# A change to a kernel

A Trainium2 kernel in Tile for eight cores. Each change is traced through the code before it is run; then its result is given, and at the end why.

## The inputs

From the reference program:

~~~python
D_MODEL = 1024
BATCH = 1
SEQ = 256
DEPTH = 2
MEM_LEN = 256
EPS = 1e-6
MIX_WIDTH = D_MODEL
GROUP_WIDTH = MIX_WIDTH // 4
GLA_HEADS = 4
GLA_DV = GROUP_WIDTH // GLA_HEADS
GLA_DK = GLA_DV // 2
GLA_RANK = 16
GLA_TAU = 16.0
GLA_CHUNK = 64
POOL_WINDOWS = (2, 4, 8, 16)
POOL_GROUPS = len(POOL_WINDOWS)
POOL_CG = GROUP_WIDTH // POOL_GROUPS
DSA_HEADS = 4
DSA_DH = GROUP_WIDTH // DSA_HEADS
IDX_HEADS = 8
IDX_DIM = 32
DSA_TOPK_MAX = 256
DSA_QBLOCK = 128
SGU_GROUPS = 4
SGU_CHUNK = 128
SGU_CG = GROUP_WIDTH // SGU_GROUPS
REL_BUCKETS = 32
REL_MAX_DIST = 128
XA_HEADS = 4
XA_DH = 64
D_FF = 2816
N_EXPERTS = 8
TOP_K = 2
D_FF_EXPERT = 3584
IN_SPLITS = (
    GLA_HEADS * GLA_DK, GLA_HEADS * GLA_DK, GROUP_WIDTH, GROUP_WIDTH, GLA_RANK,
    GROUP_WIDTH,
    GROUP_WIDTH, GROUP_WIDTH, GROUP_WIDTH, IDX_HEADS * IDX_DIM, IDX_DIM, IDX_HEADS,
    2 * GROUP_WIDTH,
)
IN_WIDTH = sum(IN_SPLITS)
kernel_name = 'hybrid_parallel_group_block'
F32 = jnp.float32
~~~

The reference program's inputs, by name, type and shape, before any split over the cores:

~~~text
x: bfloat16 [1, 256, 1024]
mem: bfloat16 [1, 256, 1024]
rel_bias: bfloat16 [32, 4]
final_norm: bfloat16 [1024]
norm_mix: bfloat16 [2, 1024]
w_in: bfloat16 [2, 1024, 2616]
gla_wa2: bfloat16 [2, 16, 128]
gla_ba: bfloat16 [2, 128]
gla_norm: bfloat16 [2, 256]
pool_w: bfloat16 [2, 4, 64, 64]
pool_b: bfloat16 [2, 4, 64]
pool_scale: bfloat16 [2, 256]
sgu_ln_g: bfloat16 [2, 256]
sgu_ln_b: bfloat16 [2, 256]
sgu_w: bfloat16 [2, 4, 128, 128]
sgu_b: bfloat16 [2, 4, 128]
w_out: bfloat16 [2, 1024, 1024]
norm_xa: bfloat16 [2, 1024]
norm_mem: bfloat16 [2, 1024]
xa_wq: bfloat16 [2, 1024, 256]
xa_wkv: bfloat16 [2, 1024, 512]
xa_wo: bfloat16 [2, 256, 1024]
norm_ffn: bfloat16 [2, 1024]
ffn_w1: bfloat16 [1, 1024, 2816]
ffn_w3: bfloat16 [1, 1024, 2816]
ffn_w2: bfloat16 [1, 2816, 1024]
router: bfloat16 [1, 1024, 8]
moe_w1: bfloat16 [1, 8, 1024, 3584]
moe_w3: bfloat16 [1, 8, 1024, 3584]
moe_w2: bfloat16 [1, 8, 3584, 1024]
~~~

## The kernel

This version passes the check below. Parts that the changes do not touch are left out, as marked.

~~~python
import math
import numpy as np
import ml_dtypes
import concourse.bass as bass
from concourse import mybir
from concourse.kernels.custom_comms.mesh import (
    tile_mesh_allgather_device,
    tile_mesh_alltoall_device,
    tile_mesh_reducescatter_device,
)
G8 = [list(range(8))]
BF = mybir.dt.bfloat16
F16 = mybir.dt.float16
F32 = mybir.dt.float32
AF = mybir.ActivationFunctionType
OP = mybir.AluOpType
# ... lines 17 to 57 left out
def _pool_band():
    out = np.zeros((8, 128, 2, 128), np.float32)
    for pid in range(8):
        hf, g = pid // 4, pid % 4
        win = (2, 4, 8, 16)[g]
        for i in range(128):
            t = hf * 128 + i
            cnt = min(t + 1, win)
            for s in range(max(0, t - win + 1), t + 1):
# ... lines 67 to 69 left out
def kernel(tc, ins, outs):
# ... lines 71 to 74 left out
    anti = np.fliplr(ident).copy()
# ... lines 76 to 80 left out
    c_bf = nc.inline_tensor(cb.astype(bfn), name="c_bf")
# ... lines 82 to 84 left out
    c_f = nc.inline_tensor(np.concatenate([ident, smask, iota1], axis=1), name="c_f")
# ... lines 86 to 96 left out
    def mkpool(**kw):
        p = tc.tile_pool(**kw)
        pools.append(p)
        return p.__enter__()
    cp = mkpool(name="cp", bufs=1)
    wp = mkpool(name="wp", bufs=1)
    ap = mkpool(name="ap", bufs=1)
    pp = mkpool(name="pp", bufs=8, space=bass.MemoryType.PSUM)
    def ps(name="ps", dt=F32, cols=512, parts=128):
        return pp.tile([128, 512 if dt == F32 else 1024], dt, name=name, tag="b")
# ... lines 107 to 178 stand in the diff
    band = cp.tile([128, 2, 128], BF, name="band")
    nc.sync.dma_start(out=band[:], in_=c_band[bass.ds(pid_s, 1), :, :].rearrange("o p (a t) -> p (o a) t", a=2))
    oh = cp.tile([33, 512], BF, name="oh")
    nc.scalar.dma_start(out=oh[:], in_=c_oh[:, :])
    rb = cp.tile([33, 1], BF, name="rb")
    nc.vector.memset(rb[:], 1.0)
    nc.scalar.dma_start(out=rb[0:32, :], in_=ins["rel_bias"][:, :])
    wa2 = cp.tile([128, 2, 32], BF, name="wa2")
    nc.scalar.dma_start(out=wa2[32:48, :, :], in_=ins["gla_wa2"].rearrange("l r c -> r l c"))
    prm = cp.tile([128, 16], BF, name="prm")
    nc.vector.memset(prm[:], 0.0)
    colw = dict(ba=0, gnorm=2, pb=4, pscale=6)
    nc.scalar.dma_start(out=prm[0:32, 0:2], in_=ins["gla_ba"].rearrange("l c -> c l"))
    nc.scalar.dma_start(out=prm[0:64, 2:4], in_=ins["gla_norm"].rearrange("l c -> c l"))
    nc.scalar.dma_start(out=prm[64:128, 4:6], in_=ins["pool_b"].rearrange("l o c -> c (l o)"))
    nc.scalar.dma_start(out=prm[64:128, 6:8], in_=ins["pool_scale"].rearrange("l c -> c l"))
    prf = cp.tile([128, 16], F32, name="prf")
    nc.vector.tensor_copy(prf[:], prm[:])
    plw = cp.tile([64, 2, 64], BF, name="plw")
    nc.scalar.dma_start(out=plw[:], in_=ins["pool_w"].rearrange("l o c d -> c (l o) d"))
    lng = cp.tile([128, 2, 64], BF, name="lng")
    lnb = cp.tile([128, 2, 64], BF, name="lnb")
    nc.scalar.dma_start(out=lng[:], in_=ins["sgu_ln_g"].rearrange("l c -> (l c)").partition_broadcast(128).rearrange("p (l c) -> p l c", l=2))
    nc.scalar.dma_start(out=lnb[:], in_=ins["sgu_ln_b"].rearrange("l c -> (l c)").partition_broadcast(128).rearrange("p (l c) -> p l c", l=2))
    sgw = cp.tile([128, 2, 128], BF, name="sgw")
    nc.scalar.dma_start(out=sgw[:], in_=ins["sgu_w"].rearrange("l o t s -> t (l o) s"))
    sgb = cp.tile([1, 2, 128], BF, name="sgb")
    nc.scalar.dma_start(out=sgb[:], in_=ins["sgu_b"].rearrange("l o t -> o l t"))
    wkv = cp.tile([128, 2, 8, 64], BF, name="wkv")
    nc.scalar.dma_start(out=wkv[:], in_=ins["xa_wkv"].rearrange("l (k p) c -> p l k c", p=128))
    rtb = cp.tile([128, 8, 8], BF, name="rtb")
# ... lines 210 to 261 stand in the diff
        for l in range(2):
            nc.gpsimd.tensor_tensor(out=wg[:, l], in0=wkv[:, l], in1=bc(gains["norm_mem"][:, l, :].unsqueeze(2), [128, 8, 64]), op=OP.mult)
        for l in range(2):
            p = ps("kvk")
            for k in range(8):
                nc.tensor.matmul(p[0:64, 0:256], wg[:, l, k, :], mn_all[:, :, k, :], start=k == 0, stop=k == 7)
            nc.scalar.copy(kv_k[:, l, :], p[0:64, 0:256])
# ... lines 269 to 272 left out
            nc.scalar.copy(kv_v[:, l].rearrange("p a c -> p (a c)"), p[:, 0:128])
        kA = cp.tile([64, 8, 512], F16, name="kA")
        vA = cp.tile([128, 8, 256], F16, name="vA")
        tile_mesh_allgather_device(tc, kA[:], kv_k[:].rearrange("p l m -> p (l m)"), "R p f -> S p R f", replica_groups=G8)
        tile_mesh_allgather_device(tc, vA[:], kv_v[:].rearrange("p l a c -> p (l a c)"), "R p f -> S p R f", replica_groups=G8)
        return kA, vA
    Tb = cp.tile([128, 256], BF, name="Tb")
    def bias_prep():
        p = ps("bias")
        nc.tensor.matmul(p[0:1, 0:512], rb[0:33, :], oh[0:33, :], start=True, stop=True)
        bv = cp.tile([1, 512], BF, name="bv")
        nc.scalar.copy(bv[:], p[0:1, 0:512])
        nc.sync.dma_start(out=bias_dram[:].unsqueeze(0), in_=bv[:])
        nc.sync.dma_start(out=Tb[:, 0:128], in_=bass.AP(bias_dram, 128, [[1, 128], [1, 128]]))
        nc.sync.dma_start(out=Tb[:, 128:256], in_=bass.AP(bias_dram, (1 - hf_s) * 256, [[1, 128], [1, 128]]))
    sgT = cp.tile([128, 2, 128], BF, name="sgT")
    def sgu_prep():
        for l in range(2):
            p = ps("sgt", BF)
            nc.tensor.transpose(p[:, 0:128], sgw[:, l, :], I_b)
            nc.vector.tensor_tensor(out=sgT[:, l, :], in0=p[:, 0:128], in1=TRIU, op=OP.mult)
    m1 = ins["moe_w1"][0, 0].rearrange("(k p) f -> p k f", p=128)
    m3 = ins["moe_w3"][0, 0].rearrange("(k p) f -> p k f", p=128)
# ... lines 296 to 304 stand in the diff
            t = wp.tile([128, 8, 256], BF, name=f"mp{len(wtiles)}", tag=f"mp{len(wtiles)}")
            pace(nc.sync.dma_start(out=t[:], in_=src[:, :, 256 * i : 256 * i + 256]), after)
            wtiles.append(t[:])
    def prefetch_area(tag, n, after=None):
        big = wp.tile([128, n, 8, 256], BF, name="ma_" + tag, tag=tag)
        for j in range(n):
            src, i = pieces[len(wtiles)]
            pace(nc.sync.dma_start(out=big[:, j], in_=src[:, :, 256 * i : 256 * i + 256]), after)
            wtiles.append(big[:, j])
# ... lines 314 to 320 stand in the diff
            for k in range(8):
                if full:
                    nc.tensor.matmul(p[0:n, 0:256], win[:, k, c0 : c0 + n], hno[:, :, k, :], start=k == 0, stop=k == 7)
                else:
                    nc.tensor.matmul(p[0:n, 0:128], win[:, k, c0 : c0 + n], hh(k), start=k == 0, stop=k == 7)
            return p
        kiT = ap.tile([128, 256], F16, name="kiT")
        p = wst(128, 128, True)
        nc.scalar.copy(kiT[:], p[:, 0:256])
        qiT = ap.tile([128, 2, 128], F16, name="qiT")
        for j in range(2):
            p = wst(512 + 128 * j, 128, False)
# ... lines 333 to 341 stand in the diff
        dts = []
        for i in range(4):
            p = ps("dots")
            for j in range(2):
                nc.tensor.matmul(p[:, 256 * j : 256 * j + 256], qiT[32 * i : 32 * i + 32, j, :], kiT[32 * i : 32 * i + 32, :], start=True, stop=True)
# ... lines 347 to 353 stand in the diff
        z3 = ap.tile([128, 128], F16, name="z3")
        p = wst(256, 128, False)
        nc.scalar.copy(z3[:], p[:, 0:128])
        zt = ap.tile([128, 2, 192], F16, name="zt")
# ... lines 358 to 372 stand in the diff
        st = ap.tile([128, 6], F32, name="st")
        nc.vector.bn_stats(out=st[:], in_=gv[:])
        mv = ap.tile([128, 2], F32, name="mv")
        nc.vector.bn_aggr(out=mv[:], in_=st[:])
        rs = ap.tile([128, 1], F32, name="rs")
        act(rs[:], mv[:, 1:2], AF.Ln, bias=epsc[:])
        act(rs[:], rs[:], AF.Exp, scale=-0.5)
        vn = ap.tile([128, 64], F32, name="vn")
        nc.vector.tensor_scalar(out=vn[:], in0=gv[:, bass.ds(g_v * 64, 64)], scalar1=mv[:, 0:1], scalar2=rs[:], op0=OP.subtract, op1=OP.mult)
        nc.gpsimd.tensor_tensor(out=vn[:], in0=vn[:], in1=lng[:, l, :], op=OP.mult)
        vnb = ap.tile([128, 64], F16, name="vnb")
        nc.gpsimd.tensor_tensor(out=vnb[:], in0=vn[:], in1=lnb[:, l, :], op=OP.add)
        oo = ap.tile([128, 2, 4, 2, 32], F16, name="oo")
        def dst(rows, m, c=0):
            return oo[rows, c, :, m, :]
        def as4(a):
            return a.rearrange("p (s t) -> p s t", s=4)
# ... lines 390 to 392 left out
        pTs = ap.tile([64, 128], F16, name="pTs")
        nc.scalar.copy(pTs[:], pw[0:64, 0:128])
        py = ps("pooly")
        nc.tensor.matmul(py[64:128, 0:128], plw[:, l, :], pTs[:], start=True, stop=True)
        nc.vector.tensor_scalar(out=dst(slice(64, 128), 0), in0=as4(py[64:128, 0:128]), scalar1=prf[64:128, 4 + l : 5 + l], scalar2=prf[64:128, 6 + l : 7 + l], op0=OP.add, op1=OP.mult)
        pm = ps("sgum")
        nc.tensor.matmul(pm[64:128, 0:128], vnb[:], sgT[:, l, :], start=True, stop=False)
        nc.tensor.matmul(pm[64:128, 0:128], ONE[0:1, 0:64], sgb[:, l, :], start=False, stop=True)
        nc.vector.tensor_tensor(out=dst(slice(64, 128), 1), in0=as4(pm[64:128, 0:128]), in1=as4(gu[64:128, :]), op=OP.mult)
# ... lines 402 to 404 left out
        act(ab[:], pl[0:32, 0:256], AF.Abs, bias=prf[0:32, l : l + 1])
        act(ab[:], ab[:], AF.Exp, scale=-1.0)
        act(ab[:], ab[:], AF.Ln, bias=ONEc[0:32, :])
        la = ap.tile([32, 256], F32, name="la", tag="la")
        nc.vector.tensor_scalar(out=la[:], in0=pl[0:32, 0:256], scalar1=prf[0:32, l : l + 1], scalar2=0.0, op0=OP.add, op1=OP.min)
        nc.vector.tensor_tensor(out=la[:], in0=la[:], in1=ab[:], op=OP.subtract)
        cs = ap.tile([32, 256], F32, name="cs", tag="cs")
        nc.vector.tensor_tensor_scan(out=cs[:], data0=SMASK[0:32, :], data1=la[:], initial=0.0, op0=OP.mult, op1=OP.add)
        eb = ap.tile([32, 256], F32, name="eb")
        act(eb[:], cs[:], AF.Exp, scale=1.0 / 16)
        enb = ap.tile([32, 256], F32, name="enb")
        act(enb[:], cs[:], AF.Exp, scale=-1.0 / 16)
        qt = ap.tile([32, 128], BF, name="qt")
        nc.vector.scalar_tensor_tensor(out=qt[:], in0=z3[0:32, :], scalar=32.0 ** -0.5, in1=eb[:, 0:128], op0=OP.mult, op1=OP.mult)
        kt = ap.tile([32, 256], F32, name="kt")
        nc.vector.tensor_tensor(out=kt[:], in0=z1[0:32, :], in1=enb[:], op=OP.mult)
# ... lines 421 to 429 left out
        nc.scalar.copy(kdt[:].rearrange("p a c -> p (a c)"), pkd[:, 0:64])
# ... lines 431 to 436 left out
        nc.scalar.copy(s1[:], pkvA[0:32, 0:64])
        nc.vector.scalar_tensor_tensor(out=s1[:], in0=s1[:], scalar=eb[:, 255:256], in1=pkvB[0:32, 0:64], op0=OP.mult, op1=OP.add)
        sa = ap.tile([32, 64], F16, name="sa")
        nc.vector.tensor_scalar(out=sa[:], in0=s1[:], scalar1=HF[0:32, :], scalar2=1.0, op0=OP.mult, op1=OP.mult)
        sb = ap.tile([32, 64], F16, name="sb")
        nc.vector.scalar_tensor_tensor(out=sb[:], in0=sa[:], scalar=eb[:, 63:64], in1=pkvA[0:32, 64:128], op0=OP.mult, op1=OP.add)
        pat = ps("att")
        nc.tensor.matmul(pat[:, 0:128], kth[:], qt[:], start=True, stop=True)
        att = ap.tile([128, 128], F16, name="att")
        nc.vector.tensor_tensor(out=att[:], in0=pat[:, 0:128], in1=BLK, op=OP.mult)
# ... lines 447 to 450 left out
        osq = ap.tile([64, 128], F16, name="osq")
        act(osq[:], po[0:64, 0:128], AF.Square)
        pms = ps("glams")
        nc.tensor.matmul(pms[0:64, 0:128], ONE[0:64, 0:64], osq[:], start=True, stop=True)
        orr = ap.tile([64, 128], F32, name="orr")
        act(orr[:], pms[0:64, 0:128], AF.Ln, bias=epsc[0:64, :], scale=1.0 / 64)
        act(orr[:], orr[:], AF.Exp, scale=-0.5)
        nc.vector.tensor_tensor(out=orr[:], in0=orr[:], in1=gs[:], op=OP.mult)
        nc.vector.tensor_tensor(out=dst(slice(0, 64), 0), in0=as4(po[0:64, 0:128]), in1=as4(orr[:]), op=OP.mult)
        m8 = ap.tile([128, 8], F32, name="m8")
        cur = sc
        for r in range(8):
            nc.vector.max(out=m8[:], in_=cur[:])
            nc.vector.match_replace(out=scw[:], in_to_replace=m8[:], in_values=cur[:], imm_value=-3e30)
            cur = scw
        pen = ap.tile([128, 256], F32, name="pen", tag="cs")
        nc.vector.tensor_scalar(out=pen[:], in0=scw[:], scalar1=-2e30, scalar2=-240000.0, op0=OP.is_gt, op1=OP.mult)
# ... lines 468 to 471 left out
        nc.vector.tensor_tensor(out=lm[:], in0=plg[:, 0:256], in1=pen[:], op=OP.add)
        prob = softmax(lm[:])
        pT = ps("pT", F16)
        for a in range(2):
            nc.tensor.transpose(pT[:, 128 * a : 128 * a + 128], prob[:, 128 * a : 128 * a + 128], I_h[:])
        pTs2 = ap.tile([128, 2, 128], F16, name="pTs2")
        nc.vector.tensor_copy(pTs2[:].rearrange("p a c -> p (a c)"), pT[:, 0:256])
# ... lines 479 to 486 stand in the diff
        nc.vector.tensor_reduce(out=mx[:], in_=lg, axis=AX.X, op=OP.max)
        nc.vector.tensor_scalar(out=mx[:], in0=mx[:], scalar1=-0.125, scalar2=1.0, op0=OP.mult, op1=OP.mult)
        e = ap.tile([128, 256], F32, name="sm_e", tag="ab")
        sm = ap.tile([128, 1], F32, name="sm_s", bufs=2)
        act(e[:], lg, AF.Exp, bias=mx[:], scale=0.125, accum_out=sm[:])
        nc.vector.reciprocal(out=sm[:], in_=sm[:])
        prob = ap.tile([128, 256], F16, name="sm_p", bufs=1)
        nc.vector.tensor_scalar(out=prob[:], in0=e[:], scalar1=sm[:], scalar2=1.0, op0=OP.mult, op1=OP.mult)
        return prob
    def out_proj(oo, wout):
# ... lines 497 to 503 stand in the diff
            for g in range(4):
                for m in range(2):
                    nc.tensor.matmul(p[:, 32 * c : 32 * c + 32], wout[:, g, m, 128 * c : 128 * c + 128], osel[:, g, m, :], start=n == 0, stop=n == 7)
                    n += 1
        return nc.vector.tensor_tensor(out=hT[:].rearrange("p k t -> p (k t)"), in0=hT[:].rearrange("p k t -> p (k t)"), in1=p[:, 0:256], op=OP.add)
    def cross(l, xw, kA, vA):
        wq, wo = xw
        hq = rms(hT, gains["norm_xa"][:, l, :], "hn_xa")
        p = ps("xq")
        for h in range(4):
            for k in range(8):
                nc.tensor.matmul(p[0:64, 32 * h : 32 * h + 32], wq[:, k, 64 * h : 64 * h + 64], hq[:, k, :], start=k == 0, stop=k == 7)
        qs = ap.tile([64, 128], F16, name="xqs")
        nc.scalar.copy(qs[:], p[0:64, 0:128])
        plg = ps("xlg")
        for h in range(4):
            nc.tensor.matmul(plg[32 * h : 32 * h + 32, 0:256], qs[:, 32 * h : 32 * h + 32], kA[:, h, 256 * l : 256 * l + 256], start=True, stop=True, tile_position=(0, 32 * h))
        prob = softmax(plg[:, 0:256])
        pT = ps("xpT", F16)
        for a in range(2):
            nc.tensor.transpose(pT[:, 128 * a : 128 * a + 128], prob[:, 128 * a : 128 * a + 128], I_h[:])
        pTs = ap.tile([128, 2, 128], F16, name="xpTs")
        nc.vector.tensor_copy(pTs[:].rearrange("p a c -> p (a c)"), pT[:, 0:256])
        po = ps("xo")
        for h in range(4):
            r = slice(64 * (h % 2), 64 * (h % 2) + 64)
            c = slice(32 * (h // 2), 32 * (h // 2) + 32)
            for a in range(2):
                v = vA[:, 4 + h, 128 * l + 64 * a : 128 * l + 64 * a + 64]
                nc.tensor.matmul(po[r, c], v, pTs[:, a, 32 * h : 32 * h + 32], start=a == 0, stop=a == 1)
        os_ = ap.tile([128, 2, 32], F16, name="xos")
        nc.scalar.copy(os_[:].rearrange("p a t -> p (a t)"), po[:, 0:64])
        p = ps("xwo")
        for c in range(8):
            for a in range(2):
# ... lines 539 to 547 stand in the diff
        if eng == 0:
# ... lines 549 to 575 stand in the diff
            for j in range(2):
                c = 2 * c2 + j
                for a, n in ((0, 128), (1, 128), (2, 96)):
                    nc.tensor.matmul(p[:, 256 * j : 256 * j + 256], f2[0:n, a, 128 * c : 128 * c + 128], acts[0:n, a, :], start=a == 0, stop=a == 2)
            evac_part(part, p, c2, c2 % 2)
        return part
    bias_prep()
# ... lines 583 to 617 stand in the diff
    lgt = ap.tile([32, 8], F32, name="lgt")
    nc.vector.tensor_copy(lgt[:], pr[0:32, 0:8])
    rm8 = ap.tile([32, 8], F32, name="rm8")
    nc.vector.max(out=rm8[:], in_=lgt[:])
    nm1 = ap.tile([32, 1], F32, name="nm1")
    nc.vector.tensor_scalar(out=nm1[:], in0=rm8[:, 0:1], scalar1=-1.0, scalar2=1.0, op0=OP.mult, op1=OP.mult)
    re = ap.tile([32, 8], F32, name="re")
    act(re[:], lgt[:], AF.Exp, bias=nm1[:])
    rsel = ap.tile([32, 8], F32, name="rsel")
    rsm = ap.tile([32, 1], F32, name="rsm")
    nc.vector.scalar_tensor_tensor(out=rsel[:], in0=lgt[:], scalar=rm8[:, 1:2], in1=re[:], op0=OP.is_ge, op1=OP.mult, accum_out=rsm[:])
# ... lines 629 to 647 stand in the diff
    nc.vector.tensor_copy(mskb[:], msk[:])
    psl = ps("slot")
    nc.tensor.matmul(psl[:, 0:2], STRI, mskb[:], start=True, stop=False)
    nc.tensor.matmul(psl[:, 1:2], ONE, mskb[:, 0:1], start=False, stop=True)
    slot = ap.tile([128, 2], F32, name="slot")
    nc.vector.scalar_tensor_tensor(out=slot[:], in0=psl[:, 0:2], scalar=1.0, in1=msk[:], op0=OP.add, op1=OP.mult)
    def moe_pass(base, part, first_pass):
        sel = ap.tile([128, 2, CAP], BF, name="sel")
        selg = ap.tile([128, 2, CAP], BF, name="selg")
        for a in range(2):
            nc.vector.tensor_scalar(out=sel[:, a, :], in0=IOTA1[:, base : base + CAP], scalar1=slot[:, a : a + 1], scalar2=1.0, op0=OP.is_equal, op1=OP.mult)
            nc.vector.tensor_scalar(out=selg[:, a, :], in0=IOTA1[:, base : base + CAP], scalar1=slot[:, a : a + 1], scalar2=gate[:, a : a + 1], op0=OP.is_equal, op1=OP.mult)
        xg = ap.tile([128, 8, CAP], BF, name="xg", tag="t2c")
        for h in range(2):
            p = ps("xg")
            for k in range(4):
                for a in range(2):
                    nc.tensor.matmul(p[:, CAP * k : CAP * k + CAP], hntok[:, a, 128 * (4 * h + k) : 128 * (4 * h + k) + 128], sel[:, a, :], start=a == 0, stop=a == 1)
            d = xg[:, 4 * h : 4 * h + 4, :].rearrange("p k c -> p (k c)")
            if h == 0:
                nc.scalar.copy(d, p[:, 0:512])
            else:
                nc.vector.tensor_copy(d, p[:, 0:512])
        pg = ps("pg", BF)
        for a in range(2):
# ... lines 673 to 678 stand in the diff
            for j in range(2):
                w = wtiles[2 * (f // 2) + j]
                for k in range(8):
                    nc.tensor.matmul(p[:, CAP * j : CAP * j + CAP], w[:, k, 128 * (f % 2) : 128 * (f % 2) + 128], xg[:, k, :], start=k == 0, stop=k == 7)
            s = ap.tile([128, CAP], F32, name="msilu", bufs=3)
            act(s[:], p[:, 0:CAP], AF.Silu)
            nc.vector.tensor_tensor(out=ac[:, f, :], in0=s[:], in1=p[:, CAP : 2 * CAP], op=OP.mult)
        ys = ap.tile([128, 1024], BF, name="ys", tag="t2b")
        p0, p1 = ps("y0"), ps("y1")
        for f in range(28):
            for j, p in ((0, p0), (1, p1)):
                nc.tensor.matmul(p[:, 0:512], ac[:, f, :], w2[f][:, 512 * j : 512 * j + 512], start=f == 0, stop=f == 27)
        nc.scalar.copy(ys[:, 0:512], p0[:, 0:512])
        nc.vector.tensor_copy(ys[:, 512:1024], p1[:, 0:512])
        for c2 in range(4):
            p = ps("my")
            for j in range(2):
                c = 2 * c2 + j
                nc.tensor.matmul(p[:, 256 * j : 256 * j + 256], ys[:, 128 * c : 128 * c + 128], pgs[:], start=True, stop=True)
# ... lines 698 to 714 stand in the diff
    for p in reversed(pools):
        p.__exit__(None, None, None)
~~~

## The check

Each version is built for the chip and then run in the instruction-level simulator with its race detector on. The run must end, and the outputs must be finite and agree with the reference within bounds. A version can fail by a data race, a semaphore race, a deadlock, NaN or inf, wrong values, a read of memory that it has not written, or a refusal by the build. The simulator fills memory that was never written with NaN and refuses most reads of bytes that still belong to an earlier tile. Tile gives a tile its slot at its first write; tiles of one tag take their slots in the order in which the code first writes them, while other ready work may be reordered; a deadlock over slots is found when the kernel is built.

## Change 1, to the kernel above

~~~diff
--- before.py
+++ after.py
@@ -107,72 +107,146 @@
     pid_s = nc.sync.partition_id()
     g_s = nc.sync.snap(pid_s % 4)
     hf_s = nc.sync.snap(pid_s // 4)
-    hf_v = nc.vector.snap(nc.vector.partition_id() // 4)
-    pid_p = nc.gpsimd.partition_id()
-    hf_p = nc.gpsimd.snap(pid_p // 4)
-    g_v = nc.vector.snap(nc.vector.partition_id() % 4)
+    pid_v = nc.vector.partition_id()
+    hf_v = nc.vector.snap(pid_v // 4)
+    hf_a = nc.scalar.snap(nc.scalar.partition_id() // 4)
+    g_v = nc.vector.snap(pid_v % 4)
     xt = ap.tile([32, 1024], BF, name="xt", tag="t2a")
     nc.sync.dma_start(out=xt[:], in_=ins["x"][0])
-    mt = ap.tile([32, 1024], BF, name="mt", tag="t2b")
-    nc.scalar.dma_start(out=mt[:], in_=ins["mem"][0])
     cbt = cp.tile([128, 768], BF, name="cbt")
-    nc.scalar.dma_start(out=cbt[:], in_=c_bf[:, :])
+    nc.scalar.dma_start(out=cbt[:, 0:128], in_=c_bf[:, 0:128])
+    grow = cp.tile([72, 128], BF, name="grow")
+    for i, nm in enumerate(("norm_mix", "norm_xa", "norm_ffn", "norm_mem")):
+        nc.scalar.dma_start(out=grow[16 * i : 16 * i + 16, :], in_=ins[nm].rearrange("l (k p) -> (l k) p", p=128))
+    nc.scalar.dma_start(out=grow[64:72, :], in_=ins["final_norm"].rearrange("(k p) -> k p", p=128))
     I_b, J_b, BLK, TRIU, STRI, ONE = (cbt[:, i * 128 : (i + 1) * 128] for i in range(6))
-    I_h = cp.tile([128, 128], F16, name="I_h")
-    nc.vector.tensor_copy(I_h[:], I_b)
-    cft = cp.tile([128, 640], F32, name="cft")
-    nc.scalar.dma_start(out=cft[:], in_=c_f[:, :])
-    I_f, SMASK, IOTA1 = cft[:, 0:128], cft[:, 128:384], cft[:, 384:640]
-    gains = {}
-    for nm in ("norm_mix", "norm_xa", "norm_ffn", "norm_mem"):
-        t = cp.tile([128, 2, 8], BF, name="g_" + nm)
-        nc.scalar.dma_start(out=t[:], in_=ins[nm].rearrange("l (k p) -> p l k", p=128))
-        gains[nm] = t
-    t = cp.tile([128, 8], BF, name="g_final")
-    nc.scalar.dma_start(out=t[:], in_=ins["final_norm"].rearrange("(k p) -> p k", p=128))
-    g_final = t
     epsc = cp.tile([128, 1], F32, name="epsc")
     nc.vector.memset(epsc[:], EPS)
     ONEc = cp.tile([128, 1], F32, name="onec")
     nc.vector.memset(ONEc[:], 1.0)
+    ones_h = cp.tile([128, 128], F16, name="ones_h")
+    nc.vector.memset(ones_h[:], 1.0)
+    gT = cp.tile([128, 72], BF, name="gT")
+    gains = {nm: gT[:, 16 * i : 16 * i + 16].rearrange("p (l k) -> p l k", l=2) for i, nm in enumerate(("norm_mix", "norm_xa", "norm_ffn", "norm_mem"))}
+    g_final = gT[:, 64:72]
+    def bc(a, shape):
+        return a.to_broadcast(shape)
+    def pace(d, after):
+        for i in after if isinstance(after, (list, tuple)) else (after,):
+            if i is not None:
+                tc.add_manual_dep(d.ins, i.ins.name, mybir.DependencyInfo(mybir.DependencyClass.Sync, mybir.DependencyReason.DATA), reason="pace")
     OFF = dict(aq=0, ak=128, av=256, ag=512, lr=768, bu=784, cq=1040, ck=1296, cv=1552, qi=1808, ki=2064, wi=2096, du=2104, dv=2360)
-    WIN = 1224
-    def load_win(l):
+    WIN = 1256
+    def load_win(l, first=None, rest=None):
         w = wp.tile([128, 8, WIN], BF, name=f"win{l}", tag="win")
         src = ins["w_in"][l]
-        def ld(c0, start, n):
-            nc.sync.dma_start(out=w[:, :, c0 : c0 + n], in_=src[:, start if isinstance(start, int) else bass.ds(start, n)][:, 0:n].rearrange("(k p) c -> p k c", p=128) if not isinstance(start, int) else src[:, start : start + n].rearrange("(k p) c -> p k c", p=128))
-        for j in range(4):
-            ld(128 + 32 * j, OFF["ki"], 32)
-        ld(512, OFF["qi"], 256)
-        ld(64, g_s * 64 + OFF["ck"], 64)
-        ld(0, g_s * 32 + OFF["ak"], 32)
-        ld(32, OFF["lr"], 32)
-        ld(256, g_s * 32 + OFF["aq"], 64)
-        ld(320, g_s * 64 + OFF["cq"], 64)
-        ld(384, g_s * 64 + OFF["ag"], 64)
-        ld(448, g_s * 64 + OFF["du"], 64)
-        ld(768, g_s * 64 + OFF["av"], 64)
-        ld(832, g_s * 64 + OFF["cv"], 64)
-        ld(896, g_s * 64 + OFF["bu"], 64)
-        ld(960, OFF["dv"], 256)
-        ld(1216, OFF["wi"], 8)
+        def ld(c0, start, n, after=None):
+            v = src[:, start : start + n] if isinstance(start, int) else src[:, bass.ds(start, n)]
+            i = nc.sync.dma_start(out=w[:, :, c0 : c0 + n], in_=v.rearrange("(k p) c -> p k c", p=128))
+            if after is not None:
+                pace(i, after)
+        ld(512, OFF["qi"], 296, first)
+        ld(808, OFF["dv"], 256, first)
+        nc.vector.tensor_copy(w[:, :, 128:256].rearrange("p k (j c) -> p k j c", j=4), bc(w[:, :, 768:800].unsqueeze(2), [128, 8, 4, 32]))
+        r = rest() if callable(rest) else rest
+        ld(64, g_s * 64 + OFF["ck"], 64, r)
+        ld(0, g_s * 32 + OFF["ak"], 32, r)
+        ld(32, OFF["lr"], 32, r)
+        ld(256, g_s * 32 + OFF["aq"], 64, r)
+        ld(320, g_s * 64 + OFF["cq"], 64, r)
+        ld(1064, g_s * 64 + OFF["av"], 64, r)
+        ld(1128, g_s * 64 + OFF["cv"], 64, r)
+        ld(1192, g_s * 64 + OFF["bu"], 64, r)
+        ld(384, g_s * 64 + OFF["ag"], 64, r)
+        ld(448, g_s * 64 + OFF["du"], 64, r)
         return w
-    def load_wout(l):
+    def load_wout(l, after=None):
         w = wp.tile([128, 4, 2, 1024], BF, name=f"wout{l}", tag="wout")
         src = ins["w_out"][l].rearrange("(m h g p) c -> h m p g c", m=2, h=2, g=4, p=64)
         for m in range(2):
             for h in range(2):
-                nc.sync.dma_start(out=w[64 * h : 64 * h + 64, :, m, :], in_=src[h, m])
+                pace(nc.sync.dma_start(out=w[64 * h : 64 * h + 64, :, m, :], in_=src[h, m]), after)
         return w
-    def load_xw(l):
+    def load_xw(l, after=None):
         w = wp.tile([128, 4096], BF, name=f"xw{l}", tag="xw")
         wq = w[:, 0:2048].rearrange("p (k c) -> p k c", k=8)
         wo = w[:, 2048:4096].rearrange("p (k c) -> p k c", k=2)
-        nc.sync.dma_start(out=wq, in_=ins["xa_wq"][l].rearrange("(k p) c -> p k c", p=128))
-        nc.sync.dma_start(out=wo, in_=ins["xa_wo"][l].rearrange("(k p) c -> p k c", p=128))
+        pace(nc.sync.dma_start(out=wq, in_=ins["xa_wq"][l].rearrange("(k p) c -> p k c", p=128)), after)
+        pace(nc.sync.dma_start(out=wo, in_=ins["xa_wo"][l].rearrange("(k p) c -> p k c", p=128)), after)
         return wq, wo
-    win0 = load_win(0)
+    hT = cp.tile([128, 8, 32], F32, name="hT")
+    seg = {"load": None, "ops": []}
+    TABLE = (AF.Exp, AF.Ln, AF.Gelu_apprx_tanh, AF.Tanh, AF.Silu)
+    def nosync(frm, to):
+        tc.add_manual_dep(frm.ins, to.ins.name, mybir.DependencyInfo(mybir.DependencyClass.NoSync, mybir.DependencyReason.DATA), reason="order")
+    def act_set(name):
+        i = nc.scalar.preload_act_table_set(name)
+        for o in seg["ops"]:
+            nosync(i, o)
+        seg["ops"] = []
+        seg["load"] = i
+    def act(out, in_, f, bias=None, scale=None, **kw):
+        i = act_raw(out, in_, f, bias, scale, **kw)
+        if f in TABLE:
+            nosync(i, seg["load"])
+            seg["ops"].append(i)
+        return i
+    def act_raw(out, in_, f, bias=None, scale=None, **kw):
+        a = dict(kw)
+        if bias is not None:
+            a["bias"] = bias
+        if scale is not None:
+            a["scale"] = scale
+        return nc.scalar.activation(out, in_, f, **a)
+    done = {}
+    def rms(src, gain, name, out_dt=F16):
+        sq = ap.tile([128, 8, 32], F16, name="rms_sq", bufs=2)
+        act(sq[:], src[:], AF.Square)
+        p = ps("rms_ps")
+        for k in range(8):
+            nc.tensor.matmul(p[:, 0:32], ones_h[:], sq[:, k, :], start=k == 0, stop=k == 7)
+        hg = src
+        if gain is not None:
+            hg = ap.tile([128, 8, 32], F32, name="rms_hg", tag="rms_hg", bufs=2)
+            nc.vector.tensor_tensor(out=hg[:], in0=src[:], in1=bc(gain.unsqueeze(2), [128, 8, 32]), op=OP.mult)
+        ln = ap.tile([128, 32], F32, name="rms_ln", bufs=2)
+        act(ln[:], p[:, 0:32], AF.Ln, bias=epsc[:], scale=1.0 / 1024)
+        act(ln[:], ln[:], AF.Exp, scale=-0.5)
+        o = ap.tile([128, 8, 32], out_dt, name=name, bufs=1)
+        done["rms"] = nc.vector.tensor_tensor(out=o[:], in0=hg[:], in1=bc(ln[:].unsqueeze(1), [128, 8, 32]), op=OP.mult)
+        return o
+    def warm(src, n):
+        p = ps("warm")
+        v = src[:].rearrange("p k t -> p (k t)")
+        for _ in range(n):
+            nc.tensor.matmul(p[:, 0:256], ones_h[:], v, start=True, stop=True)
+    def tin(src, dst):
+        p = ps("tin", BF)
+        for k in range(8):
+            nc.tensor.transpose(p[:, 32 * k : 32 * k + 32], src[:, 128 * k : 128 * k + 128], I_b[0:32, 0:32])
+        nc.vector.tensor_copy(dst[:].rearrange("p k t -> p (k t)"), p[:, 0:256])
+    def gather_hn(hn, name):
+        o = ap.tile([128, 8, 8, 32], F16, name="hn_all", tag="hn_all", bufs=1)
+        tile_mesh_allgather_device(tc, o[:].rearrange("p r k t -> p r (k t)"), hn[:].rearrange("p k t -> p (k t)"), "R p f -> S p R f", replica_groups=G8)
+        return o
+    act_set("natural_log_exp_and_others")
+    tin(xt, hT)
+    pgt = ps("gT", BF)
+    nc.tensor.transpose(pgt[:, 0:72], grow[:], I_b[0:72, 0:72])
+    nc.vector.tensor_copy(gT[:], pgt[:, 0:72])
+    hn = rms(hT, gains["norm_mix"][:, 0, :], "hn_mix")
+    rms0 = done["rms"]
+    win0 = load_win(0, None, rms0)
+    hn_all = gather_hn(hn, "mix0")
+    warm(hn, 10)
+    nc.scalar.dma_start(out=cbt[:, 128:768], in_=c_bf[:, 128:768])
+    cft = cp.tile([128, 640], F32, name="cft")
+    nc.scalar.dma_start(out=cft[:], in_=c_f[:, :])
+    I_f, SMASK, IOTA1 = cft[:, 0:128], cft[:, 128:384], cft[:, 384:640]
+    I_h = cp.tile([128, 128], F16, name="I_h")
+    nc.vector.tensor_copy(I_h[:], I_b)
+    mt = ap.tile([32, 1024], BF, name="mt", tag="t2b")
+    nc.scalar.dma_start(out=mt[:], in_=ins["mem"][0])
     hft = cp.tile([128, 258], F32, name="hft")
     nc.sync.dma_start(out=hft[:], in_=c_hf[bass.ds(hf_s, 1), :, :].rearrange("o p c -> p (o c)"))
     CAUS, HF, NHF = hft[:, 0:256], hft[:, 256:257], hft[:, 257:258]
@@ -210,52 +284,14 @@
     nc.scalar.dma_start(out=rtb[:], in_=ins["router"][0].rearrange("(k p) e -> p k e", p=128))
     rtf = cp.tile([128, 8, 8], F32, name="rtf")
     nc.vector.tensor_copy(rtf[:], rtb[:])
-    def bc(a, shape):
-        return a.to_broadcast(shape)
-    hT = cp.tile([128, 8, 32], F32, name="hT")
-    def act(out, in_, f, bias=None, scale=None, **kw):
-        a = dict(kw)
-        if bias is not None:
-            a["bias"] = bias
-        if scale is not None:
-            a["scale"] = scale
-        return nc.scalar.activation(out, in_, f, **a)
-    def rms(src, gain, name, out_dt=F16):
-        sq = ap.tile([128, 8, 32], F16, name="rms_sq", bufs=2)
-        act(sq[:], src[:], AF.Square)
-        p = ps("rms_ps")
-        for k in range(8):
-            nc.tensor.matmul(p[:, 0:32], ONE, sq[:, k, :], start=k == 0, stop=k == 7)
-        hg = src
-        if gain is not None:
-            hg = ap.tile([128, 8, 32], F32, name="rms_hg", tag="rms_hg", bufs=2)
-            nc.vector.tensor_tensor(out=hg[:], in0=src[:], in1=bc(gain.unsqueeze(2), [128, 8, 32]), op=OP.mult)
-        ln = ap.tile([128, 32], F32, name="rms_ln", bufs=2)
-        act(ln[:], p[:, 0:32], AF.Ln, bias=epsc[:], scale=1.0 / 1024)
-        act(ln[:], ln[:], AF.Exp, scale=-0.5)
-        o = ap.tile([128, 8, 32], out_dt, name=name, bufs=1)
-        nc.vector.tensor_tensor(out=o[:], in0=hg[:], in1=bc(ln[:].unsqueeze(1), [128, 8, 32]), op=OP.mult)
-        return o
-    def tin(src, dst):
-        p = ps("tin", BF)
-        for k in range(8):
-            nc.tensor.transpose(p[:, 32 * k : 32 * k + 32], src[:, 128 * k : 128 * k + 128], I_b[0:32, 0:32])
-        nc.vector.tensor_copy(dst[:].rearrange("p k t -> p (k t)"), p[:, 0:256])
-    def gather_hn(hn, name):
-        o = ap.tile([128, 8, 8, 32], F16, name="hn_all", tag="hn_all", bufs=1)
-        tile_mesh_allgather_device(tc, o[:].rearrange("p r k t -> p r (k t)"), hn[:].rearrange("p k t -> p (k t)"), "R p f -> S p R f", replica_groups=G8)
-        return o
-    tin(xt, hT)
-    hn = rms(hT, gains["norm_mix"][:, 0, :], "hn_mix")
-    hn_all = gather_hn(hn, "mix0")
-    mT = cp.tile([128, 8, 32], F32, name="mT")
-    tin(mt, mT)
-    mn = rms(mT, None, "mn")
-    mn_all = ap.tile([128, 8, 8, 32], F16, name="mn_all", tag="part")
-    tile_mesh_allgather_device(tc, mn_all[:].rearrange("p r k t -> p r (k t)"), mn[:].rearrange("p k t -> p (k t)"), "R p f -> S p R f", replica_groups=G8)
     kv_k = cp.tile([64, 2, 256], F16, name="kv_k")
     kv_v = cp.tile([128, 2, 2, 64], F16, name="kv_v")
     def kv_compute():
+        mT = ap.tile([128, 8, 32], F32, name="mT")
+        tin(mt, mT)
+        mn = rms(mT, None, "mn")
+        mn_all = ap.tile([128, 8, 8, 32], F16, name="mn_all", tag="part")
+        tile_mesh_allgather_device(tc, mn_all[:].rearrange("p r k t -> p r (k t)"), mn[:].rearrange("p k t -> p (k t)"), "R p f -> S p R f", replica_groups=G8)
         wg = cp.tile([128, 2, 8, 64], F16, name="wkvg")
         mnc = ap.tile([128, 8, 256], F16, name="mnc", tag="hn_all")
         nc.gpsimd.tensor_copy(mnc[:].rearrange("p k (r t) -> p k r t", r=8), mn_all[:].rearrange("p r k t -> p k r t"))
@@ -296,9 +332,6 @@
     m2 = ins["moe_w2"][0, 0].rearrange("(f p) c -> p f c", p=128)
     pieces = [(src, i) for i in range(14) for src in (m1, m3)]
     wtiles = []
-    def pace(d, after):
-        if after is not None:
-            tc.add_manual_dep(d.ins, after.ins.name, mybir.DependencyInfo(mybir.DependencyClass.Sync, mybir.DependencyReason.DATA), reason="pace")
     def prefetch(n, after=None):
         for _ in range(n):
             src, i = pieces[len(wtiles)]
@@ -314,7 +347,7 @@
     def mixers(l, hn_all, win):
         hno = ap.tile([128, 2, 8, 128], F16, name="hno")
         first = nc.vector.tensor_copy(hno[:, 0].rearrange("p k (r t) -> p k r t", r=4), hn_all[:, bass.ds(hf_v * 4, 4), :, :].rearrange("p r k t -> p k r t"))
-        nc.vector.tensor_copy(hno[:, 1].rearrange("p k (r t) -> p k r t", r=4), hn_all[:, bass.ds(4 - hf_v * 4, 4), :, :].rearrange("p r k t -> p k r t"))
+        nc.scalar.copy(hno[:, 1].rearrange("p k (r t) -> p k r t", r=4), hn_all[:, bass.ds(4 - hf_a * 4, 4), :, :].rearrange("p r k t -> p k r t"))
         hh = lambda k: hno[:, 0, k, :]
         def wst(c0, n, full):
             p = ps("z")
@@ -333,9 +366,9 @@
             nc.vector.tensor_copy(qiT[:, j, :], p[:, 0:128])
         pn2 = ps("n2")
         for k in range(8):
-            nc.tensor.matmul(pn2[:, 0:264], hh(k), win[:, k, 960:1224], start=k == 0, stop=k == 7)
+            nc.tensor.matmul(pn2[:, 0:264], hh(k), win[:, k, 800:1064], start=k == 0, stop=k == 7)
         wi = ap.tile([128, 8], F32, name="wi")
-        nc.vector.tensor_copy(wi[:], pn2[:, 256:264])
+        nc.vector.tensor_copy(wi[:], pn2[:, 0:8])
         sc = ap.tile([128, 256], F32, name="sc")
         scw = ap.tile([128, 256], F32, name="scw")
         rl = ap.tile([128, 4, 512], F32, name="rl", tag="ac")
@@ -347,7 +380,13 @@
             act(rl[:, i, :], p[:, 0:512], AF.Relu)
         for h in range(8):
             i, j = h % 4, h // 4
-            nc.vector.scalar_tensor_tensor(out=sc[:], in0=rl[:, i, 256 * j : 256 * j + 256], scalar=wi[:, h : h + 1], in1=CAUS if h == 0 else sc[:], op0=OP.mult, op1=OP.add)
+            r = rl[:, i, 256 * j : 256 * j + 256]
+            if h == 1:
+                nc.vector.tensor_scalar(out=scw[:], in0=r, scalar1=wi[:, h : h + 1], scalar2=1.0, op0=OP.mult, op1=OP.mult)
+            else:
+                acc = sc if h % 2 == 0 else scw
+                nc.vector.scalar_tensor_tensor(out=acc[:], in0=r, scalar=wi[:, h : h + 1], in1=CAUS if h == 0 else acc[:], op0=OP.mult, op1=OP.add)
+        nc.vector.tensor_tensor(out=sc[:], in0=sc[:], in1=scw[:], op=OP.add)
         z1 = ap.tile([128, 256], F16, name="z1")
         p = wst(0, 128, True)
         nc.scalar.copy(z1[:], p[:, 0:256])
@@ -358,15 +397,17 @@
         for a in range(2):
             p = ps("n1")
             for k in range(8):
-                nc.tensor.matmul(p[:, 0:192], hno[:, a, k, :], win[:, k, 768:960], start=k == 0, stop=k == 7)
+                nc.tensor.matmul(p[:, 0:192], hno[:, a, k, :], win[:, k, 1064:1256], start=k == 0, stop=k == 7)
             nc.scalar.copy(zt[:, a, :], p[:, 0:192])
         p4 = wst(384, 128, False)
         gv = ap.tile([128, 256], F32, name="gv")
-        act(gv[:], pn2[:, 0:256], AF.Gelu_apprx_tanh)
+        act_set("gelu_apprx_tanh_and_others")
+        act(gv[:], pn2[:, 8:264], AF.Gelu_apprx_tanh)
         gu = ap.tile([128, 128], F32, name="gu")
         act(gu[64:128, :], p4[64:128, 0:128], AF.Gelu_apprx_tanh)
         tg = ap.tile([64, 128], F32, name="tg")
         act(tg[:], p4[0:64, 0:128], AF.Tanh, scale=0.5)
+        act_set("natural_log_exp_and_others")
         gs = ap.tile([64, 128], F32, name="gs")
         nc.vector.scalar_tensor_tensor(out=gs[:], in0=tg[:], scalar=1.0, in1=p4[0:64, 0:128], op0=OP.add, op1=OP.mult)
         nc.vector.tensor_scalar(out=gs[:], in0=gs[:], scalar1=prf[0:64, 2 + l : 3 + l], scalar2=0.5, op0=OP.mult, op1=OP.mult)
@@ -479,8 +520,10 @@
         pc = ps("dsao")
         for a in range(2):
             nc.tensor.matmul(pc[0:64, 0:128], zt[:, a, 64:128], pTs2[:, a, :], start=a == 0, stop=a == 1)
-        nc.vector.tensor_copy(dst(slice(0, 64), 1), as4(pc[0:64, 0:128]))
-        nc.gpsimd.tensor_copy(oo[:, 1], oo[:, 0])
+        nc.gpsimd.tensor_copy(oo[64:128, 1], oo[64:128, 0])
+        nc.gpsimd.tensor_copy(dst(slice(0, 64), 0, 1), dst(slice(0, 64), 0, 0))
+        nc.vector.tensor_copy(dst(slice(0, 64), 1, 0), as4(pc[0:64, 0:128]))
+        nc.scalar.copy(dst(slice(0, 64), 1, 1), as4(pc[0:64, 0:128]))
         return oo, first
     def softmax(lg):
         mx = ap.tile([128, 1], F32, name="sm_mx", bufs=2)
@@ -497,7 +540,7 @@
         rec = ap.tile([128, 8, 2, 32], F16, name="orec")
         tile_mesh_alltoall_device(tc, rec[:].rearrange("p r m t -> p r (m t)"), oo[:].rearrange("p c s m t -> p (c s) (m t)"), replica_groups=G8)
         osel = ap.tile([128, 4, 2, 32], F16, name="osel")
-        nc.vector.tensor_copy(osel[:], rec[:, bass.ds(hf_v * 4, 4), :, :])
+        done["osel"] = nc.vector.tensor_copy(osel[:], rec[:, bass.ds(hf_v * 4, 4), :, :])
         p = ps("wo")
         for c in range(8):
             n = 0
@@ -539,9 +582,12 @@
                 nc.tensor.matmul(p[:, 32 * c : 32 * c + 32], wo[:, a, 128 * c : 128 * c + 128], os_[:, a, :], start=a == 0, stop=a == 1)
         return nc.vector.tensor_tensor(out=hT[:].rearrange("p k t -> p (k t)"), in0=hT[:].rearrange("p k t -> p (k t)"), in1=p[:, 0:256], op=OP.add)
     def reduce_add(part):
-        rsum = ap.tile([128, 256], BF, name="rsum")
-        tile_mesh_reducescatter_device(tc, rsum[:], part[:].rearrange("p s k t -> p s (k t)"), "R p S f -> S p f", replica_groups=G8)
-        nc.vector.tensor_tensor(out=hT[:].rearrange("p k t -> p (k t)"), in0=hT[:].rearrange("p k t -> p (k t)"), in1=rsum[:], op=OP.add)
+        rec = ap.tile([128, 8, 256], BF, name="prec", tag="hn_all")
+        tile_mesh_alltoall_device(tc, rec[:], part[:].rearrange("p s k t -> p s (k t)"), replica_groups=G8)
+        p = ps("rsum")
+        for r in range(8):
+            nc.tensor.matmul(p[:, 0:256], I_b, rec[:, r, :], start=r == 0, stop=r == 7)
+        return nc.vector.tensor_tensor(out=hT[:].rearrange("p k t -> p (k t)"), in0=hT[:].rearrange("p k t -> p (k t)"), in1=p[:, 0:256], op=OP.add)
     def evac_part(part, p, c2, eng):
         src = p[:, 0:512].rearrange("p (c s t) -> p c s t", c=2, s=8)
         d = part[:, :, 2 * c2 : 2 * c2 + 2, :].rearrange("p s c t -> p c s t")
@@ -549,27 +595,30 @@
             nc.scalar.copy(d, src)
         else:
             nc.vector.tensor_copy(d, src)
-    def load_ffn():
+    def load_ffn(after=None):
         w = wp.tile([128, 8704], BF, name="ffn", tag="ffn")
         f1 = w[:, 0:2816].rearrange("p (k f) -> p k f", k=8)
         f3 = w[:, 2816:5632].rearrange("p (k f) -> p k f", k=8)
         f2 = w[:, 5632:8704].rearrange("p (a c) -> p a c", a=3)
-        nc.sync.dma_start(out=f1, in_=ins["ffn_w1"][0].rearrange("(k p) f -> p k f", p=128))
-        nc.sync.dma_start(out=f3, in_=ins["ffn_w3"][0].rearrange("(k p) f -> p k f", p=128))
-        nc.sync.dma_start(out=f2[:, 0:2, :], in_=ins["ffn_w2"][0, 0:256, :].rearrange("(a p) c -> p a c", p=128))
-        nc.sync.dma_start(out=f2[0:96, 2, :], in_=ins["ffn_w2"][0, 256:352, :])
+        pace(nc.sync.dma_start(out=f1, in_=ins["ffn_w1"][0].rearrange("(k p) f -> p k f", p=128)), after)
+        pace(nc.sync.dma_start(out=f3, in_=ins["ffn_w3"][0].rearrange("(k p) f -> p k f", p=128)), after)
+        pace(nc.sync.dma_start(out=f2[:, 0:2, :], in_=ins["ffn_w2"][0, 0:256, :].rearrange("(a p) c -> p a c", p=128)), after)
+        pace(nc.sync.dma_start(out=f2[0:96, 2, :], in_=ins["ffn_w2"][0, 256:352, :]), after)
         return f1, f3, f2
     def dense_ffn(hn_all, fw):
         f1, f3, f2 = fw
+        act_set("silu_and_others")
         acts = ap.tile([128, 3, 256], BF, name="facts")
         for a, n in ((0, 128), (1, 128), (2, 96)):
             p = ps("fh")
             for j, w in ((0, f1), (1, f3)):
                 for k in range(8):
-                    nc.tensor.matmul(p[0:n, 256 * j : 256 * j + 256], w[:, k, 128 * a : 128 * a + n], hn_all[:, :, k, :], start=k == 0, stop=k == 7)
+                    done["ffn"] = nc.tensor.matmul(p[0:n, 256 * j : 256 * j + 256], w[:, k, 128 * a : 128 * a + n], hn_all[:, :, k, :], start=k == 0, stop=k == 7)
+                    done.setdefault("ffn0", done["ffn"])
             s = ap.tile([128, 256], F32, name="fsilu", tag="rms_hg", bufs=2)
             act(s[0:n, :], p[0:n, 0:256], AF.Silu)
             nc.vector.tensor_tensor(out=acts[0:n, a, :], in0=s[0:n, :], in1=p[0:n, 256:512], op=OP.mult)
+        act_set("natural_log_exp_and_others")
         part = ap.tile([128, 8, 8, 32], BF, name="part", tag="part")
         for c2 in range(4):
             p = ps("fy")
@@ -583,35 +632,38 @@
     sgu_prep()
     oo, first = mixers(0, hn_all, win0)
     kA, vA = kv_compute()
-    wout0 = load_wout(0)
-    xw0 = load_xw(0)
-    fw = load_ffn()
-    win1 = load_win(1)
+    wout0 = load_wout(0, first)
+    xw0 = load_xw(0, first)
+    fw = load_ffn(first)
     out_proj(oo, wout0)
-    wout1 = load_wout(1)
-    i = cross(0, xw0, kA, vA)
-    xw1 = load_xw(1)
-    prefetch(4, i)
+    win1 = load_win(1, done["osel"], done["osel"])
+    cross(0, xw0, kA, vA)
     hn = rms(hT, gains["norm_ffn"][:, 0, :], "hn_ffn")
     hn_all = gather_hn(hn, "ffn0")
+    warm(hn, 10)
     part = dense_ffn(hn_all, fw)
+    wout1 = load_wout(1, done["ffn0"])
     reduce_add(part)
     hn = rms(hT, gains["norm_mix"][:, 1, :], "hn_mix")
     hn_all = gather_hn(hn, "mix1")
+    warm(hn, 10)
     oo, first = mixers(1, hn_all, win1)
-    prefetch(10, first)
-    prefetch_area("ffn", 4, first)
-    prefetch_area("win", 4, first)
+    xw1 = load_xw(1, first)
+    prefetch(12, first)
     out_proj(oo, wout1)
-    i = cross(1, xw1, kA, vA)
-    prefetch_area("wout", 4, i)
-    prefetch_area("xw", 2, i)
-    w2 = []
-    for j in range(14):
-        t = wp.tile([128, 2, 1024], BF, name=f"w2_{j}", tag=f"mp{j}")
-        nc.sync.dma_start(out=t[:], in_=m2[:, 2 * j : 2 * j + 2, :])
-        w2 += [t[:, 0, :], t[:, 1, :]]
+    prefetch(2, done["osel"])
+    prefetch_area("ffn", 4, done["osel"])
+    cross(1, xw1, kA, vA)
+    act_set("natural_log_exp_and_others")
     hnf = rms(hT, gains["norm_ffn"][:, 1, :], "hn_moe", F32)
+    hnh = ap.tile([128, 8, 32], F16, name="hnh")
+    nc.scalar.copy(hnh[:], hnf[:])
+    hnt = ap.tile([32, 1040], F16, name="hnt", tag="t2a")
+    p = ps("hnt", F16)
+    for k in range(8):
+        nc.tensor.transpose(p[0:32, 128 * k : 128 * k + 128], hnh[:, k, :], I_h[:])
+    nc.scalar.copy(hnt[:, 0:512], p[0:32, 0:512])
+    nc.vector.tensor_copy(hnt[:, 512:1024], p[0:32, 512:1024])
     pr = ps("rt")
     for k in range(8):
         nc.tensor.matmul(pr[0:32, 0:8], hnf[:, k, :], rtf[:, k, :], start=k == 0, stop=k == 7)
@@ -629,19 +681,21 @@
     nc.vector.reciprocal(out=rsm[:], in_=rsm[:])
     gsend = ap.tile([32, 8], F32, name="gsend")
     nc.vector.tensor_scalar(out=gsend[:], in0=rsel[:], scalar1=rsm[:], scalar2=1.0, op0=OP.mult, op1=OP.mult)
+    nc.vector.tensor_copy(hnt[:, 1024:1032], gsend[:])
+    nc.vector.tensor_tensor(out=hnt[:, 1032:1040], in0=gsend[:], in1=hnt[:, 1024:1032], op=OP.subtract)
+    hntok = ap.tile([128, 2, 1040], F16, name="hntok", tag="hn_all")
+    tile_mesh_allgather_device(tc, hntok[:], hnt[:], "R (a p) f -> S (R p) a f", replica_groups=G8, sizes={"a": 2, "p": 16})
     gate = ap.tile([128, 2], F32, name="gate")
-    tile_mesh_alltoall_device(tc, gate[:], gsend[:], "R (a p) S -> S (R p) a", replica_groups=G8, sizes={"a": 2, "p": 16})
-    hnt = ap.tile([32, 1024], BF, name="hnt", tag="t2a")
-    for h in range(2):
-        p = ps("hnt")
-        for k in range(4):
-            nc.tensor.transpose(p[0:32, 128 * k : 128 * k + 128], hnf[:, 4 * h + k, :], I_f)
-        if h == 0:
-            nc.scalar.copy(hnt[:, 0:512], p[0:32, 0:512])
-        else:
-            nc.vector.tensor_copy(hnt[:, 512:1024], p[0:32, 0:512])
-    hntok = ap.tile([128, 2, 1024], BF, name="hntok", tag="hn_all")
-    tile_mesh_allgather_device(tc, hntok[:], hnt[:], "R (a p) f -> S (R p) a f", replica_groups=G8, sizes={"a": 2, "p": 16})
+    gall = hntok[:, :, 1024:1040].rearrange("p a (h e) -> p a h e", h=2)
+    got = nc.vector.tensor_tensor(out=gate[:].unsqueeze(2), in0=gall[:, :, 0, bass.ds(pid_v, 1)], in1=gall[:, :, 1, bass.ds(pid_v, 1)], op=OP.add)
+    prefetch_area("win", 4, got)
+    prefetch_area("wout", 4, got)
+    prefetch_area("xw", 2, got)
+    w2 = []
+    for j in range(14):
+        t = wp.tile([128, 2, 1024], BF, name=f"w2_{j}", tag=f"mp{j}")
+        nc.sync.dma_start(out=t[:], in_=m2[:, 2 * j : 2 * j + 2, :])
+        w2 += [t[:, 0, :], t[:, 1, :]]
     msk = ap.tile([128, 2], F32, name="msk")
     nc.vector.tensor_scalar(out=msk[:], in0=gate[:], scalar1=0.0, scalar2=1.0, op0=OP.is_gt, op1=OP.mult)
     mskb = ap.tile([128, 2], BF, name="mskb")
@@ -673,6 +727,7 @@
             nc.tensor.transpose(pg[:, 128 * a : 128 * a + 128], selg[:, a, :], I_b)
         pgs = ap.tile([128, 256], BF, name="pgs")
         nc.scalar.copy(pgs[:].rearrange("c (r a q) -> c a r q", r=8, a=2), pg[:, 0:256].rearrange("c (a r q) -> c a r q", a=2, r=8))
+        act_set("silu_and_others")
         ac = ap.tile([128, 28, CAP], BF, name="ac", tag="ac")
         for f in range(28):
             p = ps("mh")
@@ -698,17 +753,15 @@
             evac_part(part, p, c2, c2 % 2)
     part = ap.tile([128, 8, 8, 32], BF, name="part", tag="part")
     moe_pass(0, part, True)
+    act_set("natural_log_exp_and_others")
     reduce_add(part)
-    hf_ = rms(hT, g_final[:, :], "hn_fin", F32)
+    hf_ = rms(hT, g_final[:, :], "hn_fin", BF)
     ot = ap.tile([32, 1024], BF, name="ot", tag="t2a")
-    for h in range(2):
-        p = ps("ot")
-        for k in range(4):
-            nc.tensor.transpose(p[0:32, 128 * k : 128 * k + 128], hf_[:, 4 * h + k, :], I_f)
-        if h == 0:
-            nc.scalar.copy(ot[:, 0:512], p[0:32, 0:512])
-        else:
-            nc.vector.tensor_copy(ot[:, 512:1024], p[0:32, 0:512])
+    p = ps("ot", BF)
+    for k in range(8):
+        nc.tensor.transpose(p[0:32, 128 * k : 128 * k + 128], hf_[:, k, :], I_b)
+    nc.scalar.copy(ot[:, 0:512], p[0:32, 0:512])
+    nc.vector.tensor_copy(ot[:, 512:1024], p[0:32, 512:1024])
     oall = wp.tile([32, 8, 1024], BF, name="oall", tag="wout")
     tile_mesh_allgather_device(tc, oall[:], ot[:], "R p f -> S p R f", replica_groups=G8)
     nc.sync.dma_start(out=outs[0][0].rearrange("(r t) d -> t r d", r=8), in_=oall[:])
~~~

### Trace

1. Hunks in order.
 - Ids: `hf_p`/`pid_p` go; `pid_v`, `hf_a` come.
 - `cbt` splits into columns 0:128 and 128:768. `grow` [72,128] is transposed into `gT` [128,72], which replaces five gain tiles.
 - `ones_h` is added, and `pace` accepts lists.
 - `load_win` is re-laid (WIN 1256), with a DVE replication of the `ki` columns.
 - `act_set` adds table preloads with NoSync edges; `warm` adds unread matmuls.
 - The memory norm moves into `kv_compute`.
 - Mixers: second `hno` half on ScalarE, new `pn2` columns, two score accumulators, four `oo` copies.
 - `reduce_add`: all-to-all into `prec` (tag `hn_all`) plus eight matmuls.
 - Weight loads are paced and reordered.
 - The router gate travels in `hnt` [32,1040] F16; the final norm is BF.

2. Gains. `grow` rows 16*i to 16*i+15 hold "(l k)": i=0 rows 0-15, i=3 rows 48-63, then final 64-71. All 72 rows are written before `nc.tensor.transpose(pgt[:, 0:72], grow[:], I_b[0:72, 0:72])`, whose identity lies in `cbt[:, 0:128]`, loaded by the first DMA. PSUM output is 72 BF elements, even and unit step, so each lands at its own address. Column 16*i+8*l+k matches the view "p (l k) -> p l k". `g_final = gT[:, 64:72]` has the shape the old tile had. The remaining `cbt` columns are written by a later DMA and read as J_b, BLK, TRIU, STRI, ONE only further down. Correct bytes, written before read.

3. Win columns. OFF gives qi 1808, ki 2064, wi 2096, du 2104. `ld(512, OFF["qi"], 296, first)` covers 1808-2103: qi at 512:768, ki at 768:800, wi at 800:808. dv goes to 808:1064, av/cv/bu to 1064, 1128, 1192, ending at 1256. Low columns: ak 0:32, lr 32:64, ck 64:128, ki copies 128:256, aq 256:320, cq 320:384, ag 384:448, du 448:512. No hole is left. Is the replicated block the same as the four former loads? Copy j takes columns 768:800 into 128+32j, so yes; the operand is [128,8,4,32] with one zero step, SBUF to SBUF. Readers: `win[:, k, 800:1064]` is 264 wide, wi at 0:8 and dv at 8:264, matching `pn2[:, 0:8]` and `pn2[:, 8:264]`; `win[:, k, 1064:1256]` is 192 wide in the old av, cv, bu order.

4. Can pacing on layer 0 or 1 wait on something later? `load_win(0, None, rms0)` waits on a finished-form DVE instruction already issued in code order. win1 waits on `done["osel"]`, set in `out_proj(0)` before the call, and its slot needs win0's readers, all in `mixers(0)`. wout0, xw0 and ffn wait on `first` of mixer 0. wout1 waits on `ffn0`, set by `setdefault` at the first dense matmul. xw1 waits on the first of mixer 1, after `cross(0)` has freed xw. Every edge points backwards in code, so no cycle forms.

5. Table edges. `nosync(i, seg["load"])` uses the same argument order as `pace`: first argument later. The first `act_set` stands before the first `rms`, so `seg["load"]` is set for every TABLE call. Each load depends on the previous segment's ops only. Sets: exp and ln share natural_log_exp; Silu under silu; Gelu_apprx_tanh with Tanh under the gelu_apprx_tanh set. The Trainium skill does not list Tanh in that last set; it does state that the back end places a load before any activation needing one. This stays a small open risk rather than a found fault.

6. Mixer halves. `bass.ds(4 - hf_a * 4, 4)` is 4 for hf 0 and 0 for hf 1, the same as the former DVE value, on ScalarE's own register. Scores: h=0 writes sc = CAUS + term, h=1 writes scw afresh, h=2,4,6 add to sc, h=3,5,7 to scw, then sc += scw. scw is written by h=1 before h=3 reads it. `match_replace` overwrites scw only after the sum has read it, a tracked dependence. Rounding order changes only.

7. `oo` coverage for c=1: rows 64:128 by one GpSimd copy; rows 0:64 m=0 by the second; rows 0:64 m=1 by `nc.scalar.copy` from `pc`. c=0 m=1 rows 0:64 comes from DVE. All [.,2,4,2,32] bytes are filled before the all-to-all. DVE and ScalarE both read `pc`'s bank: the Trainium skill's PSUM page says read against read on one bank and quadrant raises a collision. Tile orders any same-bank pair of two engines within a tensor, so the two reads are serialised. GpSimd operands are SBUF only.

8. `reduce_add`. The input is "p s (k t)", 8 destinations of 256; the same call in `out_proj` sends index (c s) to rank and receives by source rank. After it, `rec[:, r, :]` is rank r's partial for this core's 32 tokens. Matmuls r=0..7 with `I_b`, start at 0, stop at 7, form one group in one bank in fp32. rec is BF [128,8,256], 4096 B, in tag hn_all. First use: the earlier holder is ffn0's hn_all, read only by dense matmuls and written before. Last use: the holder is hntok, read in `moe_pass` and the gate add, both before. Could the slot wait on itself? `part` has its own tag, so no.

9. `warm` writes a bank nobody reads, on PE alone, ten groups each with start and stop; `hn` and `ones_h` are F16 and written. The slot frees after the last matmul.

10. Router path. `hnh` is [128,8,32] F16; eight transposes fill 1024 F16 columns, exactly one 2 KiB bank from `ps("hnt", F16)`. `hnt` columns 0:1024 come from ScalarE and DVE, 1024:1032 and 1032:1040 from the high and low parts of gsend. All 1040 are written before the gather. `gall` is "p a (h e)", and `bass.ds(pid_v, 1)` picks this core's expert, as the old all-to-all on S did; output `gate[:].unsqueeze(2)` and both inputs are [128,2,1]. A zero gate stays 0+0, so `is_gt` still works. hntok F16 against sel BF is a mixed pair like win BF against hno F16 in the passing code.

11. Weight pieces. mp0-11, then mp12-13, ffn 14-17, win 18-21, wout 22-25, xw 26-27: 28 pieces in order, agreeing with `wtiles[2 * (f // 2) + j]`. Is mp{j} reused safely by w2_j? Those are written after all 14 mp tiles in code and wait on the MoE readers, which need only pieces issued earlier on the queue.

12. `kv_compute` now loads, transposes and gathers `mT` locally: mt (t2b) was written at the top, mn_all keeps tag part, and mnc follows hn_all's `hno` readers. Final norm: BF `hf_`, 8 transposes with `I_b`, 1024 BF columns in one bank, rows 0:32.

13. Space: win grows 512 B, `grow` and `ones_h` 256 B each, `hnh` 512 B, hntok and hnt 96 B; rsum and the halved hn_fin give back 1024 B. The total cannot be formed from printed lines. Whether left-out lines name `hf_p` cannot be seen.

14. Weighing: no fault was followed to a failure. The riskiest access is `prec` in the hn_all slot under remote writes; the `hntok` and `hn_all` readers all stand before it in code. The table preloads are the other unknown. The forecast is a pass.

Verdict before the run: it passes the check (chance of passing: 79 in 100).

### Result

The version passed the check.

## Why change 1 passed

A near version produced NaN or inf:

~~~text
concourse.bass_interp.WorkerFailure: Worker process crashed during simulation: 1 (exit code 1), 2 (exit code 1), 3 (exit code 1), 4 (exit code 1), 5 (exit code 1), 6 (exit code 1), 7 (exit code 1), 8 (exit code 1)
Worker 1 raised bass_rust.NonfiniteError: gsend_1550 has 5 nan elements, 0.9765625%
(The other workers' errors are in this exception's `raised`, and on stderr.)
~~~

From that version to this one:

~~~diff
--- before.py
+++ after.py
@@ -682,10 +682,11 @@
     gsend = ap.tile([32, 8], F32, name="gsend")
     nc.vector.tensor_scalar(out=gsend[:], in0=rsel[:], scalar1=rsm[:], scalar2=1.0, op0=OP.mult, op1=OP.mult)
-    nc.vector.tensor_copy(hnt[:, 1024:1040], gsend[:].bitcast(F16))
+    nc.vector.tensor_copy(hnt[:, 1024:1032], gsend[:])
+    nc.vector.tensor_tensor(out=hnt[:, 1032:1040], in0=gsend[:], in1=hnt[:, 1024:1032], op=OP.subtract)
     hntok = ap.tile([128, 2, 1040], F16, name="hntok", tag="hn_all")
     tile_mesh_allgather_device(tc, hntok[:], hnt[:], "R (a p) f -> S (R p) a f", replica_groups=G8, sizes={"a": 2, "p": 16})
     gate = ap.tile([128, 2], F32, name="gate")
-    gall = hntok[:, :, 1024:1040].bitcast(F32)
-    got = nc.vector.tensor_copy(gate[:].unsqueeze(2), gall[:, :, bass.ds(pid_v, 1)])
+    gall = hntok[:, :, 1024:1040].rearrange("p a (h e) -> p a h e", h=2)
+    got = nc.vector.tensor_tensor(out=gate[:].unsqueeze(2), in0=gall[:, :, 0, bass.ds(pid_v, 1)], in1=gall[:, :, 1, bass.ds(pid_v, 1)], op=OP.add)
     prefetch_area("win", 4, got)
     prefetch_area("wout", 4, got)
~~~

The change was most likely to break where the fp32 gate travels inside an F16 buffer. The near version stored the raw bits with `nc.vector.tensor_copy(hnt[:, 1024:1040], gsend[:].bitcast(F16))`. An fp32 low half is an arbitrary 16-bit pattern; with all five F16 exponent bits set it reads as NaN or inf. The message reports that: `gsend_1550 has 5 nan elements, 0.9765625%`, and 5 of 512 is that percentage, 512 being the 32 by 16 F16 view of `gsend`. The five are patterns, not bad gates.

This version sends numbers. `hnt[:, 1024:1032]` takes the gate rounded to F16, and `op=OP.subtract` puts the remainder in `hnt[:, 1032:1040]`. Softmax weights of two experts lie between 0 and 1, so both parts are finite. The receiver adds `gall[:, :, 0, bass.ds(pid_v, 1)]` and `gall[:, :, 1, bass.ds(pid_v, 1)]` into F32, which restores the gate closely, and an unselected expert gives 0 + 0, so `is_gt` still separates them. The finite check comes from the message, the F16 reading from the code's dtypes. The Trainium skill says the Vector engine computes in FP32; what a chip would do with the bitcast copy is not run.

The trace in hindsight. Step 10 decided it: high and low parts, all 1040 columns written, zero gate kept. It never says why the split beats raw bits. Step 13's sizes hold. `hntok` gains 2 x 16 x 2 = 64 B and `hnt` 32 B, so 96 is right; `gT` at 144 B replaces five gain tiles that together held 144 B, and `prec` at 4096 B fits the `hn_all` slot. Step 8's "both before" holds: `hntok` is the last holder before the second `reduce_add`, and its readers stand before that call; mix1's gather held the tag earlier still. Step 5 guessed at Tanh's set, and step 13 left `hf_p` unseen; the pass settles both for the checker. Two details are false without consequence: step 4 puts all of win0's readers in `mixers(0)`, but the `ki` replication in `load_win` also reads it, earlier; and step 12 has `kv_compute` do the load and `mt` written at the top, but the DMA into `mt` stands outside `kv_compute`, after the mix0 gather.

To carry over. When a value is packed into a buffer of a narrower float type, check whether raw halves can form NaN or inf patterns as that type; a rounded part plus a remainder stays finite for values in range.
